# A change to a kernel

A Trainium2 kernel in raw Bass. Each change is traced through the code before it is run; then its result is given, and at the end why.

## The inputs

From the reference program:

~~~python
D_MODEL = 2048
BATCH = 1
SEQ = 256
DEPTH = 1
DEC_BATCH = 8
DEC_SEQ = 8
PAST_LEN = 2048
PAGE_SIZE = 128
MIX = D_MODEL
HEAD_DIM = 64
ATT_WIDTH = MIX // 2
N_HEADS = ATT_WIDTH // HEAD_DIM
SSM_WIDTH = MIX // 4
SSM_GROUP = 16
N_SSM_GROUPS = SSM_WIDTH // SSM_GROUP
SSM_STATE = 64
CONV_CH = MIX // 4
CONV_K = 3
ATT_PATTERNS = ((128, 1), (512, 4), (2048, 16))
ATT_SPAN = 128
ATT_BLOCK = 128
ATT_MAX_WINDOW = 2048
D_FF = -(-8 * D_MODEL // (3 * 256)) * 256
IN_COLS = 3 * ATT_WIDTH + SSM_WIDTH + 3 * CONV_CH
SPLITS = (ATT_WIDTH, 2 * ATT_WIDTH, 3 * ATT_WIDTH, 3 * ATT_WIDTH + SSM_WIDTH,
          3 * ATT_WIDTH + SSM_WIDTH + CONV_CH, 3 * ATT_WIDTH + SSM_WIDTH + 2 * CONV_CH)
DT_MIN = 0.001
DT_MAX = 0.1
RMS_EPS = 1e-6
NEG = -1e30
kernel_name = 'hymba_s5_shortconv_dilated_swa_step'
~~~

The reference program's inputs, by name, type and shape:

~~~text
x_prompt: float32 [1, 256, 2048]
x_sample: float32 [8, 8, 2048]
cache_kv: float32 [1, 8, 2048, 2, 16, 64]
state_conv: float32 [1, 8, 2, 512]
state_ssm_re: float32 [1, 8, 32, 64]
state_ssm_im: float32 [1, 8, 32, 64]
g_mix_norm: float32 [1, 2048]
w_in: float32 [1, 2048, 5120]
ssm_a_re: float32 [1, 32, 64]
ssm_a_im: float32 [1, 32, 64]
ssm_log_dt: float32 [1, 32]
ssm_b_re: float32 [1, 32, 64, 16]
ssm_b_im: float32 [1, 32, 64, 16]
ssm_c_re: float32 [1, 32, 16, 64]
ssm_c_im: float32 [1, 32, 16, 64]
ssm_d: float32 [1, 32, 16]
ssm_w_glu: float32 [1, 512, 512]
ssm_b_glu: float32 [1, 512]
conv_w: float32 [1, 3, 512]
g_out: float32 [1, 2048]
w_out: float32 [1, 2048, 2048]
g_ffn_norm: float32 [1, 2048]
w_gate: float32 [1, 2048, 5632]
w_up: float32 [1, 2048, 5632]
w_down: float32 [1, 5632, 2048]
g_final: float32 [2048]
~~~

## The kernel

This version passes the check below. Parts that the changes do not touch are left out, as marked.

~~~python
import math
from contextlib import ExitStack
import concourse.bass as bass
import numpy as np
from concourse import mybir
ALU = mybir.AluOpType
ACT = mybir.ActivationFunctionType
AX = mybir.AxisListType
F32 = mybir.dt.float32
F32R = mybir.dt.float32r
I32 = mybir.dt.int32
ds = bass.ds
P = 128
D_MODEL, SEQ, DEC_BATCH, DEC_SEQ, PAST_LEN = 2048, 256, 8, 8, 2048
NT = SEQ + DEC_BATCH * DEC_SEQ
KT = D_MODEL // P
N_HEADS, HEAD_DIM = 16, 64
ATT_WIDTH = N_HEADS * HEAD_DIM
SSM_WIDTH = CONV_CH = 512
SSM_GROUP, SSM_STATE = 16, 64
N_GROUPS = SSM_WIDTH // SSM_GROUP
ST = N_GROUPS * SSM_STATE // P
# ... lines 23 to 27 left out
NEG = -1e30
SCALE = HEAD_DIM ** -0.5
PATTERNS = ((128, 1), (512, 4), (2048, 16))
ZH, ZGB, ZGC, ZU, ZQ, ZK, ZV = 0, 4, 8, 12, 16, 24, 32
NF = 8
NC = 4
# ... lines 34 to 36 left out
KEYS_OLD = 768
KEY_TILES = (KEYS_OLD + 512) // P
NKEYS = KEY_TILES * P + DEC_BATCH * DEC_SEQ
KU = 2 * P
KN = KEY_TILES * P // KU
# ... lines 42 to 54 left out
LATE_SLOTS = (57, 61)
LATE = len(LATE_SLOTS)
# ... lines 57 to 71 left out
def constants():
    t = np.arange(P) % DEC_SEQ
    past = log_mask(multiplicity(PAST_LEN + t[:, None] - cache_positions()[None, :]))
    new = np.full((P, 2 * DEC_BATCH - 1, DEC_SEQ), NEG, np.float32)
    new[:, DEC_BATCH - 1] = log_mask(multiplicity(t[:, None] - np.arange(DEC_SEQ)[None, :]))
# ... lines 77 to 82 left out
    return np.concatenate([np.eye(P, dtype=np.float32), past, new.reshape(P, -1), first, second, keep], axis=1)
C_ID, C_PAST = 0, P
C_NEW = C_PAST + KEY_TILES * P
# ... lines 86 to 102 left out
    def __call__(self, ins, wait=True):
# ... lines 104 to 113 left out
def build(nc, a, o):
    with ExitStack() as ctx:
# ... lines 116 to 118 left out
        class Region:
            def __init__(self, start, end):
                self.pos, self.end = start, end
            def take(self, name, shape, dt=F32):
                t = at(name, shape, dt, self.pos)
                self.pos += (4 * int(np.prod(shape[1:])) + 31) // 32 * 32
                assert self.pos <= self.end, (name, self.pos, self.end)
                return t
        TILE = NT * 4
# ... lines 128 to 134 left out
        ident = keep.take("ident", [P, P])
# ... lines 136 to 142 left out
        decay = keep.take("decay", [P, ST])
        smax = keep.take("smax", [P, 8])
        rsum = keep.take("rsum", [P, 2, DEC_BATCH])
# ... lines 146 to 152 left out
        xs = scan_place.take("xs", [P, 2, NT])
# ... lines 154 to 176 left out
        osb_late = at("osb_late", [P, LATE, 2 * P], F32, H0 + ZH * TILE)
# ... lines 178 to 180 left out
        base1 = powers_place.take("base1", [P, 2, ST, TB])
        base16 = powers_place.take("base16", [P, 2, ST, TB + 1])
        ptk_late = [at("ptk_late0", [P, P], F32, H0 + ZH * TILE + 16 * P), powers_place.take("ptk_late1", [P, P])]
        ah = at("ah", [P, 2 * NC, NT], F32R, H0 + ZK * TILE)
        al = at("al", [P, 2 * NC, NT], F32R, H0 + ZV * TILE)
# ... lines 186 to 188 left out
        sall = upper.take("sall", [P, NKEYS])
        ptk = upper.take("ptk", [P, KEY_TILES + 1, P])
        qst = upper.take("qst", [P, 2, NF, 32])
        mask = upper.take("mask", [P, 3 * KU])
        mask_new = upper.take("mask_new", [P, (2 * DEC_BATCH - 1) * DEC_SEQ])
        vn = upper.take("vn", [P, ATT_WIDTH // 2])
        osb = upper.take("osb", [P, 2 * P])
        static = upper.pos
        bt = upper.take("bt", [P, 2, NC, P])
        cmat = upper.take("cmat", [P, 2, ST, 32])
        ho = upper.take("ho", [P, 2, ST, STEP1])
# ... lines 200 to 204 left out
        btmp = early.take("btmp", [P, 4, ST, 32])
        hbs = [hb, hb_odd, hb_third, hb_more]
        params = Region(early.end, early.end + 4 * NKEYS)
        par = params.take("par", [P, 15 + 1, ST])
        pari = params.take("pari", [P, ST], I32)
        h0 = params.take("h0", [P, 2, ST, DEC_BATCH])
        ptmp_made = params.take("ptmp_made", [P, 2, SEQ])
        bmat = at("bmat", [P, 2, ST, 32], F32, params.end)
# ... lines 213 to 218 left out
        ps = ctx.enter_context(nc.psum_tensor("ps", [P, 8, 512], F32))
# ... lines 220 to 225 left out
        q_zero q_ready k_used s_masked s_max p_exp s_sum pt_done pt_moved v_used vn_done vn_moved
        o_scaled o_turned o_moved late_done late_added
        vs_done vs_moved ps_done ps_masked ps_max pp_exp pp_norm ppt_done ppt_moved po_done po_moved
        tab_ready tab_copied dec_ready x_proj x_moved x_rot x_scan ssm_h c_done y_acc state_done y_glu glu_done glu_sig y_gated
# ... lines 230 to 234 left out
        S = {n: ctx.enter_context(nc.semaphore(n)) for n in names}
# ... lines 236 to 239 left out
        GEMMS = {"gu": (a["w_gu"], N_IN + N_OUT, D_FF // 512, U_IN, 2),
# ... lines 241 to 261 left out
            _, n, j = group_of(u)
            return j == n - 1
        def scan_slot(i, part):
            g = 5 * i + part
            if g < SCAN_FIRST:
                return SCAN0 + g * (SCAN1 - SCAN0) // SCAN_FIRST
            return SCAN1 + (g - SCAN_FIRST) * (SCAN_END - SCAN1) // (5 * ST - SCAN_FIRST)
# ... lines 269 to 275 stand in the diff
            r, odd = divmod(s - PROMPT0, 2)
            return [r] if 0 <= r < NF and odd == step else []
        GLU0 = PROMPT0 + 5
# ... lines 279 to 288 stand in the diff
                middle.append((5, ("glu", s - GLU0)))
            if s == SUM_SSM:
                middle.append((5, ("sum", 1)))
            if s == SUM_CONV:
                middle.append((5, ("sum", 2)))
            for b in batches(s, OUTPUT):
# ... lines 295 to 321 stand in the diff
            here = [("k", b, i, half) for i in range(KN) for b in batches(s, i) for half in range(2)]
            here += [("v", b, j, 0) for b in range(DEC_BATCH) for j in range(KEY_TILES) if START_OF[b] + VALUES + j // 2 == s]
            KV_ORDER += here
            KV_SLOT += [s] * len(here)
        KV_AT = {key: n for n, key in enumerate(KV_ORDER)}
        TURNS = sorted(range(DEC_BATCH), key=lambda b: LATE_SLOTS[b] + 1.5 if b < LATE else START_OF[b] + OUTPUT)
        def released(key):
            kind = key[0]
            return {"y": lambda: ("y_acc", key[1] + 1),
                    "x": lambda: ("x_moved", key[1] + 1),
# ... lines 332 to 337 left out
                    "bt": lambda: ("bt_moved", key[1] + 1),
                    "vn": lambda: ("vn_moved", key[1] + 1),
                    "av": lambda: ("o_scaled", key[1] + 1),
                    "turn": lambda: ("o_moved", 4 * (TURNS.index(key[1]) + 1)),
                    "pt": lambda: ("pt_moved", 4 * key[1] + (key[2] + 1 if key[2] < 2 else 4)),
                    "score": lambda: ("s_masked", 6 * key[1] + (key[2] + 1 if key[2] < 4 else 6)),
                    "late": lambda: ("late_added", key[1] + 1)}[kind]()
        BEFORE, bank_last = {}, {}
        for s in range(SLOTS):
            for part in fills(s):
                for bank, key in part:
                    BEFORE[bank, key] = released(bank_last[bank]) if bank in bank_last else ("z_done", 8)
                    bank_last[bank] = key
        block = ctx.enter_context(nc.Block())
        @block.sync
        def _(sy):
            def unit(u):
                if raw_last(u) is not None:
                    sy.wait_ge(S["w_lo"], RAW + raw_last(u) + 1)
                if u >= RAW_TO and raw_place(u) == RAW - 1:
                    sy.wait_ge(S["v_used"], KEY_TILES * DEC_BATCH)
                sy.dma_start(raw[:, raw_place(u), :], weight(u)).then_inc(RAW_IN[raw_place(u)], 16)
            def load_kv(n):
# ... lines 361 to 363 left out
                if n >= KV:
# ... lines 365 to 367 left out
                    else:
                        sy.wait_ge(S["v_used"], KEY_TILES * b + i + 1)
                elif n == KV - 1:
                    sy.wait_ge(S["w_lo"], RAW + RAW_FROM)
                kind, b, i, half = KV_ORDER[n]
                src = a["ck"][KN * b + i, :, ATT_WIDTH * half:ATT_WIDTH * half + ATT_WIDTH] if kind == "k" else a["cv"][KEY_TILES * b + i, :, :]
                sy.dma_start(kv_place(n), src).then_inc(KV_IN[n % KV], 16)
            def load_x(c):
                sy.dma_start(x1[:, 4 * c:4 * c + 4, :], a["xt"][:, 4 * c:4 * c + 4, :]).then_inc(S[f"x_back{c}"], 16)
            def at_slot(s):
                if s == 4:
                    sy.dma_start(ident[:], a["consts"][:, 0:P]).then_inc(S["ident_in"], 16)
                    sy.dma_start(halo[:, :, 2:], a["halo"]).then_inc(S["halo_in"], 16)
                    sy.dma_start(bmat[:], a["ssm_b"]).then_inc(S["b_in"], 16)
                if s == 8:
                    sy.dma_start(cmat[:], a["ssm_c"]).then_inc(S["c_in"], 16)
                    sy.dma_start(h0[:], a["state"]).then_inc(S["h0_in"], 16)
                    sy.dma_start(mask[:], a["consts"][:, C_PAST + 2 * KU:C_NEW]).then_inc(S["mask_in"], 16)
                    sy.dma_start(mask_new[:], a["consts"][:, C_NEW:C_PROMPT]).then_inc(S["mask_in"], 16)
# ... lines 387 to 390 left out
                if s == PROMPT0 + 4:
                    sy.wait_ge(S["z_done"], 20)
                    sy.dma_start(o["kv"][:, 0:NF, :], z[:, ZK:ZV, :]).then_inc(S["k_stored"], 16)
                if s == PROMPT0 + 8:
                    sy.wait_ge(S["z_done"], 28)
                    sy.dma_start(o["kv"][:, NF:2 * NF, :], z[:, ZV:ZT, :]).then_inc(S["v_stored"], 16)
                if s == PROMPT0 - 3:
                    sy.wait_ge(S["dec_ready"], ST)
                    sy.wait_ge(S["tab_ready"], ST)
                    sy.dma_start(pmask[:], a["consts"][:, C_PROMPT:C_KEEP]).then_inc(S["pmask_in"], 16)
                if s == PROMPT0 + 3:
                    sy.wait_ge(S["c_done"], ST)
                    sy.wait_ge(S["state_done"], ST)
# ... lines 404 to 434 left out
            def weights(which):
                src, first, pairs, units, _ = GEMMS[which]
                with sy.Fori(0, pairs) as it:
                    for j in range(2 * units):
                        sy.wait_ge(S["w_lo"], it * (2 * units) + (first + j + 1))
                        sy.dma_start(raw[:, j % RAW, :], src[ds(it * (2 * units) + j, 1), :, :].rearrange("a p n -> p (a n)")) \
# ... lines 441 to 454 left out
        def _(act):
# ... lines 456 to 462 left out
            def gained_high(first, c, n=4):
                for i in range(n * c, n * c + n):
                    act.activation(xh[:, i, :], x1[:, i, :], ACT.Copy, scale=vec[:, first + i:first + i + 1]).then_inc(S["m_hi"], 1)
# ... lines 466 to 468 left out
            def high(u):
                act.wait_ge(RAW_IN[raw_place(u)], 16 * raw_count(u))
                act.wait_ge(S["unit_done"], u + 1)
                act.activation(whi[:, u % SPL, :], raw[:, raw_place(u), :], ACT.Copy).then_inc(S["w_hi"], 1)
            def sample_tables(i):
                if i >= 2:
                    act.wait_ge(S["ssm_h"], i - 1)
                for j in range(2):
                    last = act.activation(tab[:, i % 2, j, SEQ:NT].rearrange("p (b s) -> p b s", s=DEC_SEQ),
                                          base1[:, j, i:i + 1, 0:DEC_SEQ].to_broadcast([P, DEC_BATCH, DEC_SEQ]), ACT.Copy)
                last.then_inc(S["tab_copied"], 1)
            def decays(i):
                if i:
                    act.wait_ge(S["x_scan"], i)
                act.activation(dec[:], keep_m[:], ACT.Copy, scale=decay[:, i:i + 1]).then_inc(S["dec_ready"], 1)
            def mixed_high(first, tile):
                for c in range(NC):
                    act.wait_ge(S["m_ready"], (0 if first == ZU else NC) + c + 1)
                    act.activation(xh[:, tile + c, :], z[:, first + c, :], ACT.Copy).then_inc(S["m_hi"], 1)
            def queries(b):
# ... lines 489 to 493 left out
                for e in range(2):
                    h = slice(64 * e, 64 * e + 64)
                    for i in range(2):
                        act.activation(qst[h, b % 2, i:NF:2, 16 * i + 8 * e:16 * i + 8 * e + 8],
                                       z[h, ZQ + i:ZQ + NF:2, SEQ + 8 * b:SEQ + 8 * b + 8], ACT.Copy).then_inc(S["q_ready"], 1)
            def exponent(b):
                act.wait_ge(S["s_max"], b + 1)
                act.activation(sall[:], sall[:], ACT.Exp, bias=smax[:, 7:8], scale=SCALE, accum_out=rsum[:, 0, b:b + 1]).then_inc(S["p_exp"], 1)
            def probabilities(b, g):
# ... lines 503 to 509 stand in the diff
                if g == 2 and b < LATE:
                    act.activation(ptk_late[b][:], ps[:, bank, 256:384], ACT.Copy).then_inc(S["pt_moved"], 1)
            def scale_output(b):
                act.wait_ge(S["v_used"], KEY_TILES * (b + 1))
                act.wait_ge(S["s_sum"], b + 1)
                if b > LATE:
                    act.wait_ge(S["o_turned"], TURNS.index(b - 1) + 1)
# ... lines 517 to 523 stand in the diff
                        act.activation(z[64 * e:64 * e + 64, ZQ + i:ZQ + NF:2, SEQ + 8 * b:SEQ + 8 * b + 8],
                                       src[:, :, 16 * i + 8 * e:16 * i + 8 * e + 8], ACT.Copy).then_inc(S["o_moved"], 1)
            def prompt_exponents(r):
                act.wait_ge(S["ps_max"], r + 1)
                for e in range(2):
                    for t, (lo, hi) in enumerate(((0, P), (P, 3 * P))):
                        n = 2 * e + t
                        act.activation(sp[:, e, lo:hi], sp[:, e, lo:hi], ACT.Exp, bias=pmax[:, 1, n:n + 1],
                                       scale=SCALE, accum_out=pmax[:, 2, n:n + 1]).then_inc(S["pp_exp"], 1)
            def prompt_probabilities(r):
                for e in range(2):
# ... lines 535 to 537 left out
                    act.activation(ptp[:, e], ps[:, 6 + e, 0:3 * P], ACT.Copy).then_inc(S["ppt_moved"], 1)
            def att_high(i):
# ... lines 540 to 544 left out
                act.activation(ah[:, i, 0:SEQ], z[:, ZQ + i, 0:SEQ], ACT.Copy, scale=vec[:, gain:gain + 1]).then_inc(S["a_hi"], 1)
            act.dma_start(raw[:, 0, :], weight(0)).then_inc(RAW_IN[0], 16)
            act.wait_ge(S["vec_in"], 16)
            act.activation(rtmp[:, 0:1], vec[:, 0:1], ACT.Copy)
            x_high(0)
            act.wait_ge(RAW_IN[0], 16)
            for kk in range(2):
                half = slice(512 * kk, 512 * kk + 512)
                act.activation(whi[:, 0, half], raw[:, 0, half], ACT.Copy).then_inc(S[("hi_first", "w_hi")[kk]], 1)
# ... lines 554 to 556 left out
            for s in range(SLOTS):
# ... lines 558 to 560 left out
                    act.wait_ge(S["y_acc"], NC)
                    for c in range(NC):
                        act.activation(z[:, ZU + c, :], z[:, ZU + c, :], ACT.Gelu_apprx_tanh).then_inc(S["y_glu"], 1)
                if GLU0 <= s < GLU0 + NC:
                    c = s - GLU0
                    act.wait_ge(S["glu_done"], c + 1)
                    act.activation(ysig[:, c, :], ps[:, 5, 0:NT], ACT.Sigmoid, bias=vec[:, V_GLU + c:V_GLU + c + 1]) \
# ... lines 568 to 578 stand in the diff
                high(s + 2)
                if s == SCAN0 - 1:
                    act.wait_ge(S["early_done"], 1)
                    sample_tables(0)
                    sample_tables(1)
                    decays(0)
                for i in range(ST):
                    if i and scan_slot(i - 1, 2) + 1 == s:
                        decays(i)
                    if i > 1 and scan_slot(i - 2, 4) + 1 == s:
# ... lines 589 to 610 left out
                for b in batches(s, OUTPUT):
                    if b >= LATE:
# ... lines 613 to 619 left out
                    probabilities(b, 1)
                for r in prompt_pair(s - 2, 0):
                    act.wait_ge(S["po_done"], r + 1)
                    act.activation(z[:, ZQ + r, 0:SEQ], ps[:, 5, 0:SEQ], ACT.Copy).then_inc(S["po_moved"], 1)
                for r in prompt_pair(s, 1):
                    prompt_probabilities(r)
                    act.wait_ge(S["vs_done"], r + 1)
# ... lines 627 to 633 stand in the diff
                if s == SAMPLE_SLOT:
                    act.wait_ge(S["o_moved"], 4 * DEC_BATCH)
                    act.activation(sqa[:, :, SEQ:NT], z[:, ZQ:ZQ + NF, SEQ:NT], ACT.Square).then_inc(S["sq_ready"], 1)
                if s == SAMPLE_SLOT + 1:
                    act.wait_ge(S["a_gain"], 1)
                    act.activation(ah[:, :, SEQ:NT], zg[:], ACT.Copy).then_inc(S["a_hi"], 1)
                for b in batches(s, -1):
# ... lines 641 to 655 left out
            def split(which, it, j):
# ... lines 657 to 659 left out
                act.activation(whi[:, j % SPL, :], raw[:, j % RAW, :], ACT.Copy).then_inc(S["w_hi"], 1)
# ... lines 661 to 663 left out
            def h_high(it):
                act.wait_ge(S["h_ready"], it + 1)
                act.activation(hh[:, ds(it * 4, 4), :], hm[:, ds(it * 4, 4), :], ACT.Copy).then_inc(S["h_hi"], 1)
# ... lines 667 to 687 left out
            def final_gain(tiles):
                for i in tiles:
                    gain = V_FIN + i
                    act.activation(yout[:, i, :], x1[:, i, :], ACT.Copy, scale=vec[:, gain:gain + 1]).then_inc(S["y_gain"], 1)
# ... lines 692 to 717 left out
            act.activation(rstd[:], ps[:, 4, 0:NT], ACT.Copy).then_inc(S["rstd_copied"], 1)
        @block.vector
        def _(dve):
# ... lines 721 to 725 left out
            def variance(bank, tiles, sums):
                dve.wait_ge(S["sq_used"], sums)
                v.tensor_scalar(var[:], ps[:, bank, 0:NT], 1.0 / (P * tiles), EPS, ALU.mult, ALU.add).then_inc(S["var_ready"], 1)
# ... lines 729 to 756 left out
            def evict(u, n):
# ... lines 758 to 762 left out
                bank = first_bank(group) + n
                if u < N_IN:
                    if BLOCKS[group] == 2:
                        dve.wait_ge(S["x_proj"], ST)
                    if BLOCKS[group] == 0:
                        dve.wait_ge(S["c_done"], ST)
                    v.tensor_tensor(z[:, 4 * BLOCKS[group] + n, :], ps[:, bank, 0:NT], rstd[:], ALU.mult).then_inc(S["z_done"], 1)
                else:
# ... lines 771 to 773 left out
                    v.tensor_tensor(x1[:, 4 * c + n, :], ps[:, bank, 0:NT], x1[:, 4 * c + n, :], ALU.add).then_inc(S["x_done"], 1)
            def mask_scores(b, i):
                if i == 0:
                    if b:
                        dve.wait_ge(S["pt_done"], 3 * b)
                    else:
                        dve.wait_ge(S["mask_in"], 32)
# ... lines 781 to 792 stand in the diff
                v.tensor_scalar(smax[:, 7:8], smax[:, 6:7], -SCALE, None, ALU.mult).then_inc(S["s_max"], 1)
            def scan(i, part):
                c_, s_ = (tab[:, i % 2, j:j + 1, :].to_broadcast([P, 2, NT]) for j in range(2))
                if part == 0:
                    dve.wait_ge(S["tab_ready"], i + 1)
                    dve.wait_ge(S["tab_copied"], i + 1)
                    dve.wait_ge(S["x_moved"], i + 1)
                    step(v.tensor_tensor(tm[:, 0:2], xs[:], c_, ALU.mult), wait=False)
                    v.tensor_tensor(tm[:, 2:4], xs[:], s_, ALU.mult).then_inc(S["x_rot"], 1)
# ... lines 802 to 826 left out
            def prompt_masks(r):
                if r == 0:
                    dve.wait_ge(S["pmask_in"], 16)
                    dve.wait_ge(S["state_done"], ST)
                else:
                    dve.wait_ge(S["ppt_done"], 2 * r)
                for e in range(2):
                    dve.wait_ge(S["ps_done"], 2 * r + e + 1)
                    for t, (lo, hi) in enumerate(((0, P), (P, 3 * P))):
                        n = 2 * e + t
                        v.tensor_tensor_reduce(out=sp[:, e, lo:hi], in0=ps[:, 6 + e, lo:hi], in1=pmask[:, lo:hi], scale=1.0, scalar=-3e38,
# ... lines 838 to 861 left out
            def att_sum(n, cols):
                step(v.tensor_tensor(sqa[:, 0:n, cols], sqa[:, n:2 * n, cols], sqa[:, 0:n, cols], ALU.add))
            dve.wait_ge(S["vec_in"], 16)
            gained_low(V_MIX, 0, 0, 2)
            for kk in range(2):
                half = slice(512 * kk, 512 * kk + 512)
                dve.wait_ge(S[("hi_first", "w_hi")[kk]], 1)
                v.tensor_tensor(wlo[:, 0, half], raw[:, 0, half], whi[:, 0, half].bitcast(F32), ALU.subtract).then_inc(S[("lo_first", "w_lo")[kk]], 1)
# ... lines 870 to 872 left out
            for s in range(SLOTS):
# ... lines 874 to 886 left out
                for it in range(NC):
                    if scan_slot(4 * it + 3, 4) + 2 == s:
# ... lines 889 to 919 left out
                if s == BT_SLOT:
                    for i in range(2):
                        dve.wait_ge(S["bt_done"], i + 1)
                        v.tensor_copy(bt[:, i].rearrange("p c n -> p (c n)"), ps[:, 6 + i, :]).then_inc(S["bt_moved"], 1)
                for n, (at, src) in enumerate(((SUM_SSM - 1, sqs), (SUM_CONV - 1, sqc))):
                    if s == at:
                        dve.wait_ge(S["sq_ready"], 5 + n)
                        step(v.tensor_tensor(src[:, 0:2], src[:, 2:4], src[:, 0:2], ALU.add))
                        v.tensor_tensor(src[:, 0], src[:, 1], src[:, 0], ALU.add).then_inc(S["sq_paired"], 1)
# ... lines 929 to 955 left out
                    att_sum(4, sample)
                    att_sum(2, sample)
                    v.tensor_tensor(sqa[:, 0, sample], sqa[:, 1, sample], sqa[:, 0, sample], ALU.add).then_inc(S["sq_added"], 1)
                for b in batches(s, TURN):
                    dve.wait_ge(S["p_exp"], b + 1)
                    v.reciprocal(rsum[:, 1, b:b + 1], rsum[:, 0, b:b + 1]).then_inc(S["s_sum"], 1)
                for b in range(LATE):
                    if s == LATE_SLOTS[b]:
                        dve.wait_ge(S["late_done"], b + 1)
                        v.scalar_tensor_tensor(out=osb_late[:, b, :], in0=ps[:, 7, 0:2 * P], scalar=rsum[:, 1, b:b + 1], in1=osb_late[:, b, :],
                                               op0=ALU.mult, op1=ALU.add).then_inc(S["late_added"], 1)
                if s == GLU0 + NC - 1:
                    for c in range(NC):
                        dve.wait_ge(S["glu_sig"], NC)
                        v.tensor_tensor(z[:, ZU + c, :], z[:, ZU + c, :], ysig[:, c, :], ALU.mult).then_inc(S["y_gated"], 1)
                if s == SUM_SSM:
                    scales_first(1, rstd_s)
                if s == SUM_SSM + 1:
                    scales_rest(1, rstd_s)
# ... lines 975 to 1097 left out
            for t in range(3):
                v.tensor_scalar(diag[:, t, :], ident[:], rstd[:, t:t + 1], None, ALU.mult).then_inc(S["diag_ready"], 1)
# ... lines 1100 to 1105 left out
        def _(pool):
            g_ = nc.gpsimd
            step = Steps(pool, S["pool_step"])
            are, aim, ldt = (vec[:, c:c + ST] for c in (V_ARE, V_AIM, V_DT))
# ... lines 1110 to 1115 left out
            def round_to(out, x, scale):
                step(g_.tensor_scalar(out, x, scale, 12582912.0, ALU.mult, ALU.add))
# ... lines 1118 to 1135 left out
            g_.memset(qst[:], 0.0).then_inc(S["q_zero"], 1)
# ... lines 1137 to 1172 left out
            def cf(i):
                return par[:, i, :].rearrange("p (s a) -> p s a", a=1).to_broadcast([P, ST, 32])
# ... lines 1175 to 1182 left out
            def powers(c_, s_):
                k = 1
                while k < TB:
                    ck_, sk_ = (x[:, :, k - 1:k].to_broadcast([P, ST, k]) for x in (c_, s_))
                    q = [ptmp_made[:, j // 2, P * (j % 2):P * (j % 2) + ST * k].rearrange("p (s n) -> p s n", n=k) for j in range(4)]
# ... lines 1188 to 1210 left out
            held = decay[:].rearrange("p (s a) -> p s a", a=1).to_broadcast([P, ST, DEC_BATCH])
# ... lines 1212 to 1236 left out
            for i in range(ST):
# ... lines 1238 to 1266 left out
            def add_squares(src, chunks, ready):
                for c in range(1, chunks):
                    pool.wait_ge(S["sq_ready"], ready + c + 1)
                    pool_sq(g_.tensor_tensor(src[:, 0:4, :], src[:, 4 * c:4 * c + 4, :], src[:, 0:4, :], ALU.add))
                pool_sq(g_.tensor_tensor(src[:, 0:2, :], src[:, 2:4, :], src[:, 0:2, :], ALU.add))
                g_.tensor_tensor(src[:, 0, :], src[:, 1, :], src[:, 0, :], ALU.add).then_inc(S["sq_added"], 1)
# ... lines 1273 to 1278 left out
        def _(pe):
            t_ = nc.tensor
            pe.sem_inc(S["unit_done"], SPL)
            def sums(src, tiles, bank):
                for n, i in enumerate(tiles):
                    last = t_.matmul(ps[:, bank, 0:NT], ones[:], src[:, i, :], start=(n == 0), stop=(n == len(tiles) - 1))
                last.then_inc(S["sq_used"], 1)
            def fill(bank, *key):
                name, value = BEFORE[bank, key]
                pe.wait_ge(S[name], value)
            def project(i):
                if i == 0:
# ... lines 1291 to 1300 stand in the diff
                pe.wait_ge(S["ssm_h"], i + 1)
                if i == 3:
                    pe.wait_ge(S["c_ready"], 1)
                fill(5, "y", i // 4)
                for plane in range(2):
                    for j, h in zip(range(i - 3, i + 1), hbs):
                        q = slice(32 * (j % 4), 32 * (j % 4) + 32)
                        last = t_.matmul(ps[q, 5, 0:NT], cmat[:, plane, j, :], h[:, plane], start=(plane == 0), stop=(plane == 1),
                                         tile_position=(0, 32 * (j % 4)))
                last.then_inc(S["c_done"], 4)
# ... lines 1311 to 1321 stand in the diff
                    heads(slice(KU, KU + NT - SEQ), lambda f: z[:, ZK + f, SEQ:NT])
                n = KV_AT["k", b, i, 0]
                for half in range(2):
                    pe.wait_ge(KV_IN[(n + half) % KV], 16 * ((n + half) // KV + 1))
                heads(slice(0, KU), lambda f: kv_place(n + f // 4)[:, KU * (f % 4):KU * (f % 4) + KU]).then_inc(S["k_used"], 1)
# ... lines 1327 to 1333 stand in the diff
                    last = t_.transpose(ps[:, bank, P * i:P * i + P], sall[:, P * n:P * n + P], ident[:])
                if g == 2:
                    for e in range(2):
                        last = t_.matmul(ps[64 * e:64 * e + 64, bank, 256:384], sall[:, KEY_TILES * P:NKEYS], ident[:], start=True, stop=True,
                                         tile_position=(0, 64 * e))
                last.then_inc(S["pt_done"], 1)
            def weigh(bank, turned, vals, start, stop):
                for c in range(4):
                    last = t_.matmul(ps[32 * c:32 * c + 32, bank, 0:2 * P], turned[:, 32 * c:32 * c + 32], vals[:, 2 * P * c:2 * P * c + 2 * P],
                                     start=start, stop=stop, tile_position=(0, 32 * c))
                return last
            def weigh_new(bank, turned, start, stop):
                for c in range(4):
                    q = slice(64 * (c // 2), 64 * (c // 2) + 64)
                    last = t_.matmul(ps[32 * c:32 * c + 32, bank, 0:2 * P], turned[q, 32 * c:32 * c + 32], vn[q, 2 * P * (c % 2):2 * P * (c % 2) + 2 * P],
                                     start=start, stop=stop, tile_position=(64 * (c // 2), 32 * c))
                return last
            def values(b, j):
                if j == 0:
                    fill(4, "av", b)
                pe.wait_ge(S["pt_moved"], 4 * b + (j // 4 + 1 if j < 8 else 4))
                if j == KEY_TILES - 1 and b >= LATE:
                    pe.wait_ge(S["vn_moved"], 1)
                    weigh_new(4, ptk[:, KEY_TILES, :], False, False)
                n = KV_AT["v", b, j, 0]
# ... lines 1359 to 1365 stand in the diff
                for i in range(2):
                    last = t_.transpose(ps[:, bank, P * i:P * i + P], src[:, P * i:P * i + P], ident[:])
                last.then_inc(S["o_turned"], 1)
            def prompt_scores(r):
                for rows, keys in ((slice(0, P), slice(0, P)), (slice(P, SEQ), slice(0, SEQ))):
                    for e in range(2):
                        if rows.start == 0:
                            fill(6 + e, "ps", r, e)
                        h = slice(64 * e, 64 * e + 64)
                        last = t_.matmul(ps[:, 6 + e, rows.start:rows.start + keys.stop], z[h, ZQ + r, rows], z[h, ZK + r, keys], start=True, stop=True)
                        if rows.start:
                            last.then_inc(S["ps_done"], 1)
            def prompt_values(r):
                fill(5, "vs", r)
                for i in range(2):
                    last = t_.transpose(ps[:, 5, P * i:P * i + P], z[:, ZV + r, P * i:P * i + P], ident[:])
                last.then_inc(S["vs_done"], 1)
            def turn_prompt(r):
                for e in range(2):
                    pe.wait_ge(S["pp_norm"], 4 * r + 2 * e + 2)
                    fill(6 + e, "ppt", r, e)
                    for i in range(3):
                        last = t_.transpose(ps[:, 6 + e, P * i:P * i + P], sp[:, e, P * i:P * i + P], ident[:])
                    last.then_inc(S["ppt_done"], 1)
            def prompt_output(r):
                pe.wait_ge(S["vs_moved"], r + 1)
                fill(5, "po", r)
                pe.wait_ge(S["ppt_moved"], 2 * r + 2)
                for k, cols, start, stop in ((0, slice(0, P), True, True), (0, slice(P, SEQ), True, False), (1, slice(P, SEQ), False, True)):
                    for e in range(2):
                        h = slice(64 * e, 64 * e + 64)
                        probs = ptp[:, e, cols.start + P * k:cols.stop + P * k]
                        last = t_.matmul(ps[h, 5, cols], vs[:, k, h], probs, start=start, stop=stop)
                last.then_inc(S["po_done"], 1)
            def glu(n):
                fill(5, "glu", n)
                pe.wait_ge(S["glu_in"], 16)
                pe.wait_ge(S["y_glu"], NC)
                for k in range(NC):
# ... lines 1405 to 1415 stand in the diff
                    glu(s - GLU0)
                if s == 8:
                    pe.wait_ge(S["sq_added"], 1)
                    sums(sq_first, [0], 7)
                if s == SUM_SSM:
                    fill(5, "sum", 1)
                    pe.wait_ge(S["sq_paired"], 1)
                    sums(sqs, [0], 5)
                if s == SUM_CONV:
                    fill(5, "sum", 2)
# ... lines 1426 to 1431 stand in the diff
                for b in batches(s, TURN + 1):
                    turn_probabilities(b, 2)
                for step in range(KN):
                    for b in batches(s, step):
                        scores(b, step)
                for j in range(0, KEY_TILES, 2):
                    for b in batches(s, VALUES + j // 2):
                        values(b, j)
                        values(b, j + 1)
                for b in batches(s, TURN):
                    turn_probabilities(b, 0)
                    turn_probabilities(b, 1)
                for r in prompt_pair(s - 2, 0):
                    prompt_output(r)
# ... lines 1446 to 1451 stand in the diff
                    for i in range(2):
                        fill(6 + i, "bt", i)
                        for c in range(NC):
                            last = t_.transpose(ps[:, 6 + i, P * c:P * c + P], bmat[:, i, 4 * c:4 * c + 4, :].rearrange("p s n -> p (s n)"), ident[:])
# ... lines 1456 to 1473 stand in the diff
            def unit(u):
                group, units, j = group_of(u)
                b0 = first_bank(group)
                pe.wait_ge(S["w_lo"], RAW + u + 1)
                for n in range(4):
                    if j == 0 and group == 1 and n == 3:
                        pe.wait_ge(S["var_ready"], 1)
# ... lines 1481 to 1486 left out
                    for kk in range(2):
# ... lines 1488 to 1499 left out
                        t_.matmul(out, whi[:, u % SPL, w], xh[:, k, :], start=first, stop=False)
                        t_.matmul(out, whi[:, u % SPL, w], xl[:, k, :], start=False, stop=False)
                        last = t_.matmul(out, wlo[:, u % SPL, w], xh[:, k, :], start=False, stop=final)
# ... lines 1503 to 1506 left out
                    if n == 1:
                        middle(u)
                end(u)
            pe.wait_ge(S["ones_set"], 1)
            for i in range(16):
                t_.matmul(ps[:, 7, 0:P], ones[:], ones[:], start=True, stop=True)
            for kk in range(2):
                pe.wait_ge(S[("lo_first", "w_lo")[kk]], (1, RAW + 1)[kk])
                pe.wait_ge(S["m_lo"], kk + 1)
                for n in range(4):
                    w = slice(512 * kk + P * n, 512 * kk + P * n + P)
                    t_.matmul(ps[:, n, 0:NT], whi[:, 0, w], xh[:, kk, :], start=(kk == 0), stop=False)
                    t_.matmul(ps[:, n, 0:NT], whi[:, 0, w], xl[:, kk, :], start=False, stop=False)
                    last = t_.matmul(ps[:, n, 0:NT], wlo[:, 0, w], xh[:, kk, :], start=False, stop=False)
# ... lines 1521 to 1523 left out
            def unit_by_bank(u, bank, xs, ready):
                pe.wait_ge(S["w_lo"], RAW + u + 1)
                for n in range(4):
                    if n == 3:
                        pe.wait_ge(S["var_ready"], ready)
                    out = ps[:, bank + n, 0:NT]
                    for kk in range(2):
                        w = slice(512 * kk + P * n, 512 * kk + P * n + P)
                        t_.matmul(out, whi[:, u % SPL, w], xs[0][:, kk, :], start=(kk == 0), stop=False)
                        t_.matmul(out, whi[:, u % SPL, w], xs[1][:, kk, :], start=False, stop=False)
                        last = t_.matmul(out, wlo[:, u % SPL, w], xs[0][:, kk, :], start=False, stop=False)
                last.then_inc(S["unit_done"], 1)
            def att_group(c):
                for j in range(4):
# ... lines 1538 to 1542 left out
                    for kk in range(2):
                        i = 2 * j + kk
                        for n in range(4):
# ... lines 1546 to 1549 left out
                            t_.matmul(out, whi[:, u % SPL, w], ah[:, i, :], start=(i == 0), stop=False)
                            t_.matmul(out, whi[:, u % SPL, w], al[:, i, :], start=False, stop=False)
                            last = t_.matmul(out, wlo[:, u % SPL, w], ah[:, i, :], start=False, stop=(i == 2 * NC - 1))
# ... lines 1553 to 1563 left out
            def last_unit(which, ah, al, it, g):
# ... lines 1565 to 1568 left out
                for n in range(4):
                    out = ps[:, 4 * g + n, 0:NT]
                    for kk in range(2):
                        k = 2 * j + kk
                        w = slice(512 * kk + P * n, 512 * kk + P * n + P)
                        t_.matmul(out, whi[:, slot, w], ah[:, k, :], start=False, stop=False)
                        t_.matmul(out, whi[:, slot, w], al[:, k, :], start=False, stop=False)
                        last = t_.matmul(out, wlo[:, slot, w], ah[:, k, :], start=False, stop=(kk == 1))
                    last.then_inc(S["last_bank"], 1)
            def group(which, ah, al, it, g, ready=None, units_less=0, units_done=0, made=None):
                _, first, _, units, before = GEMMS[which]
                pe.wait_ge(FREE[g], it + before)
                for j in range(units_done, units - units_less):
# ... lines 1582 to 1585 left out
                    for kk in range(2):
# ... lines 1587 to 1589 left out
                        for n in range(4):
                            out = ps[:, 4 * g + n, 0:NT]
                            w = slice(512 * kk + P * n, 512 * kk + P * n + P)
                            t_.matmul(out, whi[:, slot, w], ah[:, k, :], start=(k == 0), stop=False)
                            t_.matmul(out, whi[:, slot, w], al[:, k, :], start=False, stop=False)
                            last = t_.matmul(out, wlo[:, slot, w], ah[:, k, :], start=False, stop=(k == 2 * units - 1))
# ... lines 1596 to 1611 left out
            for n, (i, name, value) in enumerate(((0, "sq_joined", 2), (14, "sq_tile", 3), (15, "sq_tile", 4))):
                pe.wait_ge(S[name], value)
                for t, first in enumerate(TOKENS):
                    last = t_.matmul(ps[:, t, 0:1], sq_last[:, i, first:first + P], ones[:, 0:1], start=(n == 0), stop=(n == 2))
            last.then_inc(S["sq_used"], 1)
            for bank in (3, 4):
                for t, (lo, hi) in enumerate(((0, P), (P, 2 * P), (2 * P, NT))):
                    pe.wait_ge(S["diag_ready"], t + 1)
                    last = t_.matmul(ps[:, bank, lo:hi], ones[:], diag[:, t, P - (hi - lo):P], start=True, stop=True)
# ... lines 1621 to 1626 left out
def kernel(x_prompt, x_sample, cache_kv, state_conv, state_ssm_re, state_ssm_im, g_mix_norm, w_in, ssm_a_re, ssm_a_im,
# ... lines 1628 to 1636 left out
    ck = kv[:, pos, 0].reshape(DEC_BATCH, KN, KU, NF, P)
    ins["ck"] = ck.transpose(0, 1, 4, 3, 2).reshape(-1, P, NF * KU)
# ... lines 1639 to 1647 left out
    states = lambda x: arr(x).reshape(ST, P).T
# ... lines 1649 to 1652 left out
    ins["state"] = np.stack([arr(x)[0].reshape(DEC_BATCH, ST, P).transpose(2, 1, 0) for x in (state_ssm_re, state_ssm_im)], axis=1)
    def blocks(x):
        x = x.reshape(ST, 2, SSM_STATE, SSM_GROUP)
        out = np.zeros((ST, 2, SSM_STATE, 2, SSM_GROUP), x.dtype)
        out[:, 0, :, 0], out[:, 1, :, 1] = x[:, 0], x[:, 1]
        return out.reshape(ST, P, 32).transpose(1, 0, 2)
# ... lines 1659 to 1662 left out
    outs = {"y": (P, KT, NT), "kv": (P, 2 * NF, NT), "conv": (P, NC, 2 + 2 * DEC_BATCH), "state": (P, 2, ST, STEP1)}
# ... lines 1664 to 1684 left out
~~~

## The check

Each version is built for the chip and then run in the instruction-level simulator with its race detector on. The run must end, and the outputs must be finite and agree with the reference within bounds. A version can fail by a data race, a semaphore race, a deadlock, NaN or inf, wrong values, a read of memory that it has not written, or a refusal by the build. The simulator fills memory that was never written with NaN and refuses most reads of bytes that still belong to an earlier tile. The race detector takes semaphore waits and drains, with what follows from them, as order. Queue order serves between TensorE's matmuls and transposes, except in the row-tile case below; on another engine it does not order a compute instruction's write after an earlier compute instruction's read, whatever the distance. It also counts as data races, when nothing orders them, two engines on one PSUM bank and 32-partition quadrant, reads included; two matmuls from different row tiles of one tiling mode into one bank and quadrant; and two Pool instructions in which different Q7 cores both read or both write the same 16 partitions, the cores being counted from each operand's start partition. A wait on an engine's compute instruction covers its earlier compute instructions. Most reads of SBUF or PSUM bytes last written under another tensor's name are refused, padding included.

## Change 1, to the kernel above

~~~diff
--- before.py
+++ after.py
@@ -269,7 +269,7 @@
         def scan_parts(s):
             return [(i, part) for i in range(ST) for part in range(5) if scan_slot(i, part) == s]
         def projected(s):
-            return [i for i in range(ST) if scan_slot(i, 0) == s]
+            return [i for i in range(ST) if scan_slot(i, 0) - 1 == s]
         def batches(s, step):
             return [b for b in range(DEC_BATCH) if START_OF[b] + step == s]
         def prompt_pair(s, step):
@@ -279,10 +279,8 @@
         def fills(s):
             middle, end = [], []
             for i in range(ST):
-                if scan_slot(i, 4) + 2 == s and i % 4 == 3:
-                    middle.append((5, ("y", i // 4)))
-            for i in projected(s):
-                middle += [(6, ("x", i)), (7, ("x", i))]
+                if scan_slot(i, 4) + 1 == s and i % 4 == 3:
+                    end.append((5, ("y", i // 4)))
             for r in prompt_pair(s, 0):
                 middle += [(6, ("ps", r, 0)), (7, ("ps", r, 1))]
             if GLU0 <= s < GLU0 + NC:
@@ -295,27 +293,29 @@
                 if b >= LATE:
                     end.append((4, ("turn", b)))
             for b in batches(s, TURN + 1):
-                end.append((7, ("pt", b, 2)))
+                end.append((6, ("pt", b, 2)))
             for step in range(KN):
                 for b in batches(s, step):
-                    end.append((6, ("score", b, step)))
+                    end.append((7, ("score", b, step)))
             for b in batches(s, VALUES):
                 end.append((4, ("av", b)))
             for b in batches(s, TURN):
-                end += [(6, ("pt", b, 0)), (7, ("pt", b, 1))]
+                end += [(7, ("pt", b, 0)), (6, ("pt", b, 1))]
             for r in prompt_pair(s - 2, 0):
                 end.append((5, ("po", r)))
             for r in prompt_pair(s, 1):
                 end += [(6, ("ppt", r, 0)), (7, ("ppt", r, 1)), (5, ("vs", r))]
+            for i in projected(s):
+                end += [(5, ("x", i)), (6, ("x", i))]
             if s == BT_SLOT:
                 end += [(6, ("bt", 0)), (7, ("bt", 1))]
             if s == VN_SLOT:
-                end.append((7, ("vn", 0)))
+                end.append((6, ("vn", 0)))
             for b in range(LATE):
                 if s == LATE_SLOTS[b]:
-                    end.append((7, ("late", b)))
+                    end.append((6, ("late", b)))
                 if s == LATE_SLOTS[b] + 1:
-                    end.append((7, ("turn", b)))
+                    end.append((6, ("turn", b)))
             return middle, end
         KV_ORDER, KV_SLOT = [], []
         for s in range(SLOTS):
@@ -503,7 +503,7 @@
                 act.wait_ge(S["pt_done"], 3 * b + g + 1)
                 if g == 0 and b:
                     act.wait_ge(S["v_used"], KEY_TILES * b)
-                bank, w = (7 if g else 6), (4 if g < 2 else 2)
+                bank, w = (6 if g else 7), (4 if g < 2 else 2)
                 new = g == 2 and b >= LATE
                 act.activation(ptk[:, 4 * g:4 * g + w + new, :].rearrange("p a n -> p (a n)"), ps[:, bank, 0:(w + new) * P], ACT.Copy) \
                     .then_inc(S["pt_moved"], 1 + new)
@@ -517,7 +517,7 @@
                 act.activation(osb_late[:, b, :] if b < LATE else osb[:], ps[:, 4, 0:2 * P], ACT.Copy, scale=rsum[:, 1, b:b + 1]).then_inc(S["o_scaled"], 1)
             def move_output(b):
                 act.wait_ge(S["o_turned"], TURNS.index(b) + 1)
-                bank = 7 if b < LATE else 4
+                bank = 6 if b < LATE else 4
                 for e in range(2):
                     for i in range(2):
                         src = ps[64 * e:64 * e + 64, bank, P * i:P * i + P].rearrange("p (c n) -> p c n", n=32)
@@ -568,11 +568,11 @@
                         .then_inc(S["glu_sig"], 1)
                 for r in prompt_pair(s, 0):
                     prompt_exponents(r)
-                for i in projected(s):
+                for i in projected(s - 1):
                     act.wait_ge(S["x_proj"], i + 1)
                     if i:
                         act.wait_ge(S["x_rot"], i)
-                    act.activation(xs[:], ps[:, 6:8, 0:NT], ACT.Copy).then_inc(S["x_moved"], 1)
+                    act.activation(xs[:], ps[:, 5:7, 0:NT], ACT.Copy).then_inc(S["x_moved"], 1)
                 if s == N_IN - 1:
                     act.wait_ge(S["unit_done"], SPL + N_IN)
                     mixed_high(ZU, 12)
@@ -627,7 +627,7 @@
                     act.activation(vs[:].rearrange("p a n -> p (a n)"), ps[:, 5, 0:2 * P], ACT.Copy).then_inc(S["vs_moved"], 1)
                 if s == VN_SLOT:
                     act.wait_ge(S["vn_done"], 1)
-                    act.activation(vn[:], ps[:, 7, :], ACT.Copy).then_inc(S["vn_moved"], 1)
+                    act.activation(vn[:], ps[:, 6, :], ACT.Copy).then_inc(S["vn_moved"], 1)
                 for b in range(LATE):
                     if s == LATE_SLOTS[b] + 1:
                         move_output(b)
@@ -781,12 +781,12 @@
                         dve.wait_ge(S["early_done"], 1)
                 dve.wait_ge(S["k_used"], KN * b + i + 1)
                 m = max(i - 2, 0) * KU
-                v.tensor_tensor_reduce(out=sall[:, KU * i:KU * i + KU], in0=ps[:, 6, 0:KU], in1=mask[:, m:m + KU], scale=1.0, scalar=-3e38,
+                v.tensor_tensor_reduce(out=sall[:, KU * i:KU * i + KU], in0=ps[:, 7, 0:KU], in1=mask[:, m:m + KU], scale=1.0, scalar=-3e38,
                                        op0=ALU.add, op1=ALU.max, accum_out=smax[:, i:i + 1]).then_inc(S["s_masked"], 1)
                 if i < KN - 1:
                     return
                 new = 8 * (DEC_BATCH - 1 - b)
-                v.tensor_tensor_reduce(out=sall[:, KEY_TILES * P:NKEYS], in0=ps[:, 6, KU:KU + 64], in1=mask_new[:, new:new + 64], scale=1.0,
+                v.tensor_tensor_reduce(out=sall[:, KEY_TILES * P:NKEYS], in0=ps[:, 7, KU:KU + 64], in1=mask_new[:, new:new + 64], scale=1.0,
                                        scalar=-3e38, op0=ALU.add, op1=ALU.max, accum_out=smax[:, 5:6]).then_inc(S["s_masked"], 1)
                 dve.wait_ge(S["s_masked"], 6 * b + 6)
                 step(v.tensor_reduce(smax[:, 6:7], smax[:, 0:6], AX.X, ALU.max))
@@ -1291,10 +1291,10 @@
                     pe.wait_ge(S["bt_moved"], 2)
                     pe.wait_ge(S["u_turned"], 32)
                 for plane, src in enumerate((z[:, ZU:ZU + NC, :], zr)):
-                    fill(6 + plane, "x", i)
+                    fill(5 + plane, "x", i)
                     row = 32 * ((i + 2 * plane) % 4)
                     q = slice(row, row + 32)
-                    last = t_.matmul(ps[:, 6 + plane, 0:NT], bt[q, plane, i // 4, :], src[q, i // 4, :], start=True, stop=True,
+                    last = t_.matmul(ps[:, 5 + plane, 0:NT], bt[q, plane, i // 4, :], src[q, i // 4, :], start=True, stop=True,
                                      tile_position=(row, 0))
                 last.then_inc(S["x_proj"], 1)
             def read_out(i):
@@ -1311,11 +1311,11 @@
             def scores(b, i):
                 if i == 0:
                     pe.wait_ge(S["q_ready"], 4 * (b + 1))
-                fill(6, "score", b, i)
+                fill(7, "score", b, i)
                 def heads(cols, keys):
                     for half in range(2):
                         for c in range(4):
-                            last = t_.matmul(ps[32 * c:32 * c + 32, 6, cols], qst[:, b % 2, 2 * c + half, :], keys(2 * c + half),
+                            last = t_.matmul(ps[32 * c:32 * c + 32, 7, cols], qst[:, b % 2, 2 * c + half, :], keys(2 * c + half),
                                              start=(half == 0), stop=(half == 1), tile_position=(0, 32 * c))
                     return last
                 if i == KN - 1:
@@ -1327,7 +1327,7 @@
             def turn_probabilities(b, g):
                 if g == 0:
                     pe.wait_ge(S["p_exp"], b + 1)
-                bank = 7 if g else 6
+                bank = 6 if g else 7
                 fill(bank, "pt", b, g)
                 for i in range(4 if g < 2 else 2):
                     n = 4 * g + i
@@ -1359,7 +1359,7 @@
                 pe.wait_ge(KV_IN[n % KV], 16 * (n // KV + 1))
                 weigh(4, ptk[:, j, :], kv_place(n), j == 0, j == KEY_TILES - 1).then_inc(S["v_used"], 1)
             def turn_output(b):
-                bank, src = (4, osb) if b >= LATE else (7, osb_late[:, b, :])
+                bank, src = (4, osb) if b >= LATE else (6, osb_late[:, b, :])
                 if b >= LATE:
                     pe.wait_ge(S["o_scaled"], b + 1)
                 fill(bank, "turn", b)
@@ -1405,11 +1405,6 @@
                     last = t_.matmul(ps[:, 5, 0:NT], wglu[:, k, P * n:P * n + P], z[:, ZU + k, :], start=(k == 0), stop=(k == NC - 1))
                 last.then_inc(S["glu_done"], 1)
             def middle(s):
-                for i in range(3, ST, 4):
-                    if scan_slot(i, 4) + 2 == s:
-                        read_out(i)
-                for i in projected(s):
-                    project(i)
                 for r in prompt_pair(s, 0):
                     prompt_scores(r)
                 if GLU0 <= s < GLU0 + NC:
@@ -1426,6 +1421,9 @@
                     pe.wait_ge(S["sq_paired"], 2)
                     sums(sqc, [0], 5)
             def end(s):
+                for i in range(3, ST, 4):
+                    if scan_slot(i, 4) + 1 == s:
+                        read_out(i)
                 for b in batches(s, OUTPUT):
                     if b >= LATE:
                         turn_output(b)
@@ -1446,6 +1444,8 @@
                 for r in prompt_pair(s, 1):
                     turn_prompt(r)
                     prompt_values(r)
+                for i in projected(s):
+                    project(i)
                 if s == BT_SLOT:
                     pe.wait_ge(S["bt_ready"], 3)
                     pe.wait_ge(S["ident_in"], 16)
@@ -1456,18 +1456,18 @@
                         last.then_inc(S["bt_done"], 1)
                 if s == VN_SLOT:
                     pe.wait_ge(S["z_done"], 28)
-                    fill(7, "vn", 0)
+                    fill(6, "vn", 0)
                     for i in range(4):
                         for e in range(2):
-                            last = t_.matmul(ps[64 * e:64 * e + 64, 7, P * i:P * i + P], z[:, ZV + 4 * e + i, SEQ:NT], ident[:], start=True, stop=True,
+                            last = t_.matmul(ps[64 * e:64 * e + 64, 6, P * i:P * i + P], z[:, ZV + 4 * e + i, SEQ:NT], ident[:], start=True, stop=True,
                                              tile_position=(0, 64 * e))
                     last.then_inc(S["vn_done"], 1)
                 for b in range(LATE):
                     if s == LATE_SLOTS[b]:
-                        fill(7, "late", b)
+                        fill(6, "late", b)
                         pe.wait_ge(S["vn_moved"], 1)
                         pe.wait_ge(S["pt_moved"], 4 * b + 4)
-                        weigh_new(7, ptk_late[b], True, True).then_inc(S["late_done"], 1)
+                        weigh_new(6, ptk_late[b], True, True).then_inc(S["late_done"], 1)
                     if s == LATE_SLOTS[b] + 1:
                         pe.wait_ge(S["late_added"], b + 1)
                         turn_output(b)
~~~

### Trace

1. Hunks in order.
 - `projected(s)` now selects `scan_slot(i, 0) - 1 == s`.
 - `fills`: "y" moves from middle at scan slot + 2 to end at + 1, still bank 5. "x" moves from middle on banks 6/7 to end on banks 5/6, after the prompt keys. "score" moves from bank 6 to 7. "pt" group 0 moves to 7, and groups 1 and 2 to 6. "vn", "late" and the late "turn" move from 7 to 6.
 - ACT: `probabilities` and `move_output` swap banks. The xs copy uses `projected(s - 1)` and reads `ps[:, 5:7, 0:NT]`. The vn copy reads bank 6.
 - DVE: both reductions of `mask_scores` read bank 7.
 - PE: `project`, `scores`, `turn_probabilities`, `turn_output`, the vn matmuls and `weigh_new` change banks. `read_out` goes to the start of end, and `project` goes after the prompt turns.

2. Projection timing. For i with `scan_slot(i,0) = g`, PE projects in end(g-1), after `middle`. ACT copies in slot s where `projected(s - 1)` holds, that is `scan_slot(i,0) - 1 == s - 1`, so s = g as before. DVE `scan(i, 0)` waits `x_moved >= i+1`. Does the earlier projection read `bt` too soon? For i = 0 it keeps `bt_moved >= 2` and `u_turned >= 32`. BT_SLOT and SCAN0 are in omitted lines, but a projection in the same slot as "bt" would stand before it on the PE queue. Whether SCAN0 - 1 exceeds BT_SLOT cannot be read here. The ordinary reading is a BT slot well before SCAN0.

3. Projection banks. Plane 0 writes bank 5 and plane 1 writes bank 6: row 32*(i%4) and row 32*((i+2)%4). These are different row tiles, but the two planes use different banks. Successive i into bank 5 use rows 0, 32 and so on. `fill(5, "x", i)` waits `x_moved >= i` if the previous key is x, which also means PE's earlier write completed. If the previous key is y, the wait is `y_acc`, whose reader follows `c_done`. Closed by the fill.

4. Read-out. In end(s), `read_out(i)` stands first, and the fills append "y" to `end` before the turn keys. It waits `ssm_h >= i+1`, and its value comes from scan part 4 in the previous slot. For i = 3, could `fill(5, "y", 0)` wait for a copy of an x that is projected later? The order in `fills` equals the PE order, so it waits only for an x already projected. ACT reads that x after `x_rot >= i`, which depends on DVE scan parts. The y adder's DVE position is still `scan_slot(4 * it + 3, 4) + 2 == s`. A next x on bank 5 in the same end(s) would wait for `y_acc` from a DVE slot one later. PE can stall there, but DVE reaches that slot only if its own waits before it do not need the stalled PE. Deciding lines are omitted, so this stays unproven either way.

5. Order of banks 6 and 7 in end. `fills` lists pt 2 (6), scores (7), pt 0 (7), pt 1 (6), ppt (6, 7), x (5, 6), bt, vn (6), late (6), late turn (6). PE's end uses the same sequence. The release of "pt", `4*b + (g+1 or 4)`, is a `pt_moved` count and does not name a bank, so it stays valid. The `ptk_late` copy reads `ps[:, bank, 256:384]`, and its bank follows the swap.

6. Score group. Four column tiles use `tile_position=(0, 32 * c)` and write 32 partitions of bank 7 each. The new columns KU to KU+64 are read by the second reduction from bank 7. Writer and readers agree: `k_used` orders them, and `s_masked` 6*b + count releases the bank.

7. vn: the writer is `ps[64 * e:64 * e + 64, 6, ...]`, the fill is (6, "vn", 0), and ACT reads bank 6 after `vn_done`. Agreed.

8. Late path. PE at s = 57 (b = 0) and 61 (b = 1) runs `weigh_new(6, ptk_late[b], True, True).then_inc(S["late_done"], 1)`. Who reads this result? The DVE slot loop does: `dve.wait_ge(S["late_done"], b + 1)` and then `in0=ps[:, 7, 0:2 * P]`. No hunk touches that line. The product lies in bank 6, and DVE reads columns 0 to 255 of bank 7. Bank 7's latest contents are a score or a pt 0 group of some batch. It has certainly been written, so a refusal for unwritten bytes does not arise.

9. Consequence in values. `osb_late[:, b, :]` receives rsum times scores or transposed probabilities where the new-key part of the output belonged. It then goes by `turn_output` and `move_output` into z at the sample columns of batches 0 and 1. The attention output of two of eight batches is wrong.

10. Is that read also unordered? Bank 7's next writer after the late matmul is gated by its own key. After a score the gate is `s_masked`, set by a mask reduction that can stand before the late read on DVE. After pt 0 the gate is `pt_moved`, an ACT count. Neither covers the late DVE read. The `late_added` wait comes only at the end of end(58) and end(62), after `scores(b, step)` and `turn_probabilities(b, 0)` of those slots. The `w_lo` wait of unit 58 looks to units split about two slots ahead (ACT issues `high(s + 2)`), so it need not cover DVE's late read of slot 57. A score or pt 0 in slot 58 or 62 then writes bank 7 beside the read.

11. By the Trainium skill's PSUM page, two engines on one bank and quadrant collide, reads included. START_OF is omitted, but each batch puts five score slots and a turn on bank 7. Six later batches share the input phase, so at least one of these slots very probably touches bank 7.

12. Weighing. The wrong source bank in the late addition is certain on every schedule. It breaks the release protocol of bank 7, so the race detector should object to the unguarded DVE read before any output comparison. Should the batch layout leave slots 57, 58, 61 and 62 free of bank 7, finite wrong values remain. The possible stall of step 4 ranks lower. The forecast is failure, first as a data race on PSUM bank 7, with wrong values as the alternative.

Verdict before the run: it fails with a data race (chance of passing: 2 in 100).

### Result

The version failed with a data race.

~~~text
PsumBankConflict: PSUM bank conflict (core 0): PE WRITE(ps) and the earlier DVE READ(ps) both use PSUM bank 7, partitions 0-31, and nothing orders them: the earlier instruction is DVE instruction #328 and engine PE is only synchronized with DVE instructions through #326.
Prior Instruction I-3312 : DVE TensorScalarPtr wait:S[late_done]>=1 out=[dt.float32@osb_late_88_set:[[512, 128], [1, 256]]] in=[dt.float32@ps_set+3584:[[4096, 128], [1, 256]], dt.float32@rsum_59_set+8:[[16, 128], [1, 1]], dt.float32@osb_late_88_set:[[512, 128], [1, 256]]] op0=AluOpType.mult reverse0=False op1=AluOpType.add reverse1=False apply_transpose=False is_tensor_scalar_addr=False is_scalar_tensor_tensor=True is_tensor_tensor_scan=False negate_second_output=False  update:S[late_added]++1
Current Instruction I-7019 :  PE Matmult wait:S[s_masked]>=22 out=[dt.float32@ps_set+3840:[[4096, 32], [1, 64]]] in=[dt.float32@z_87_set+7936:[[12800, 128], [1, 64]], dt.float32@qst_100_set+256:[[512, 128], [1, 32]]] start_tensor_calc=True stop_tensor_calc=False tile_size=(128, 32) tile_position=(0, 0) 
~~~

## Trying a fix

Steps 8 to 10 found this fault: DVE #328, waiting `late_done` >= 1, still reads bank 7 at `ps_set+3584`, though the product lies in bank 6. The PE matmul at `ps_set+3840` waits only for `s_masked` >= 22, which covers DVE through #326. The read has to follow `weigh_new` to bank 6.

~~~diff
--- before.py
+++ after.py
@@ -963,5 +963,5 @@
                     if s == LATE_SLOTS[b]:
                         dve.wait_ge(S["late_done"], b + 1)
-                        v.scalar_tensor_tensor(out=osb_late[:, b, :], in0=ps[:, 7, 0:2 * P], scalar=rsum[:, 1, b:b + 1], in1=osb_late[:, b, :],
+                        v.scalar_tensor_tensor(out=osb_late[:, b, :], in0=ps[:, 6, 0:2 * P], scalar=rsum[:, 1, b:b + 1], in1=osb_late[:, b, :],
                                                op0=ALU.mult, op1=ALU.add).then_inc(S["late_added"], 1)
                 if s == GLU0 + NC - 1:
~~~

In bank 6 the read follows `late_done`, and the next key there is released by `late_added`, which that same instruction raises, so both ends are ordered. Columns 0 to 255 are those that `weigh_new` writes. The other printed readers of banks 5, 6 and 7 agree with their writers. What remains is a second fault hidden behind this one, such as the read-out stall of step 5 or a reader in left-out lines; the earlier scan slots had already run in the failing version, which makes that less likely. Chance of passing: 85 in 100.

The patched version passed the check.

The run confirms that moving the DVE read to bank 6 cures both the order and the source; it was not run on a chip. No order is added and nothing of the change is given up. That the earlier scan slots "had already run in the failing version" rests on the left-out `SCAN0`, `SCAN1` and `SCAN_END`. The read-out stall that the try places in step 5 is that of step 4; the pass settles it for this check only.

## Why change 1 failed

The rule is printed in the check: two engines on one PSUM bank and quadrant need an order, reads included. Before the change, "late" and its reader shared bank 7, so the next fill there waited for `late_added`. The Trainium skill's PSUM page says that a TensorE write beside a VectorE access to one bank and quadrant raises a collision error and spoils reads, so overlap would harm a chip. Even without overlap, the late addition takes the wrong operand.

The trace in hindsight. The forecast was right, in both the kind of failure and the place.

Step 10 claims more than the printed lines show in "The `late_added` wait comes only at the end of end(58) and end(62)": `released` maps "late" to `late_added`, so the next bank 6 fill after each late key waits for it too. That fill may be the late turn itself or an earlier one, which START_OF and other left-out lines decide. The message shows that no such wait covered the racing score.

Step 8's "a score or a pt 0 group" and step 11's "Six later batches share the input phase" rest on the left-out START_OF. For batch 0 the message settles the first: the wait is the release of key ("score", 3, 3), so a score was bank 7's last key and the racing write is score (3, 4). It also settles slot 58: that score follows the late matmul of end(57) on the PE queue and precedes the `late_added` wait of end(58).

Step 10's remark on `w_lo` rests on left-out lines. The doubts of steps 2 and 4 are settled for this check: the patched version keeps both timings and passes.

To carry over. When a buffer moves to another PSUM bank and the release table is keyed by bank, match every reader on every engine to the new bank, including readers in lines that the diff does not touch. A reader left on the old bank loses its guard as well as its data.
